# A change to a kernel

A Trainium2 kernel in raw Bass. Each change is traced through the code before it is run; then its result is given, and at the end why.

## The inputs

From the reference program:

~~~python
D_MODEL = 2048
BATCH = 1
SEQ = 256
DEPTH = 1
N_MEM = 256
BRANCH_W = 1024
N_BRANCH = 3
CHUNK = 128
SG_GROUPS = 8
SG_GROUP_W = BRANCH_W // SG_GROUPS
SSM_GROUP_W = 16
SSM_GROUPS = BRANCH_W // SSM_GROUP_W
SSM_STATE = 64
XA_HEADS = 4
XA_HEAD_DIM = BRANCH_W // XA_HEADS
N_IN = 7 * BRANCH_W + N_BRANCH * D_MODEL
EPS = 1e-6
DT_MIN = 1e-3
DT_MAX = 1e-1
EIG_CLIP = 1e-4
N_MIXERS = 2
GRID_W = 64
N_HEADS = 16
HEAD_DIM = D_MODEL // N_HEADS
WIN_H_MAX = 8
WIN_W = 16
CONV_WIDTH = 31
D_FF = 4 * D_MODEL
N_CONV_LAYERS = (DEPTH + N_MIXERS - 1) // N_MIXERS
N_NA_LAYERS = DEPTH // N_MIXERS
NORM_EPS = 1e-5
_drawn_inputs = setup_inputs
def setup_inputs(seed=0):
    out = dict(first_inputs(seed))
    for name, value in second_inputs(seed + 1).items():
        if name != "x":
            out[name + "_2"] = value
    return out
def setup_inputs(seed=0):
    import zlib
    import numpy as np
    out = dict(_drawn_inputs(seed))
    spreads = {}
    factors = {'mem_norm_g': 8.0,
     'sg_ln_g': 18.998,
     'sg_ln_b': 64.0,
     'ssm_a_re': 64.0,
     'ssm_a_im': 27.88,
     'ssm_log_dt': 28.112,
     'ssm_b_re': 38.296,
     'ssm_b_im': 38.296,
     'ssm_c_re': 37.992,
     'ssm_c_im': 38.536,
     'glu_w': 16.614,
     'glu_b': 64.0,
     'norm_mix_g_2': 6.061,
     'norm_ffn_g_2': 3.997,
     'final_norm_g_2': 7.809,
     'conv_b_pw1_2': 6.134,
     'conv_b_dw_2': 10.161,
     'conv_ln_g_2': 5.571,
     'conv_ln_b_2': 6.591,
     'conv_b_pw2_2': 4.078,
     'sg_b': 3.342}
    for name, (base, spread) in spreads.items():
        noise = np.random.default_rng([zlib.crc32(name.encode()), seed]).standard_normal(out[name].shape)
        drawn = base * np.exp(spread * noise) if base else spread * noise
        out[name] = __import__('jax').numpy.asarray(drawn.astype(out[name].dtype))
    for name, factor in factors.items():
        out[name] = (out[name] * factor).astype(out[name].dtype)
    return out
~~~

## The kernel

This version passes the check below. Parts that the changes do not touch are left out, as marked.

~~~python
import math
from contextlib import ExitStack
import numpy as np
import concourse.bass as bass
from concourse import mybir
F32 = mybir.dt.float32
F32R = mybir.dt.float32r
I32 = mybir.dt.int32
ALU = mybir.AluOpType
ACT = mybir.ActivationFunctionType
AX = mybir.AxisListType.X
T = 256
KB = 256
RAW, WN = 3, 4
CH = 1024
MAGIC = 12582912.0
C_OFF = {}
_n = 0
for _name, _w in (("pre", 16), ("memg", 16), ("post", 16), ("glub", 8), ("d", 8), ("mix", 16), ("ffn", 16),
                  ("fin", 16), ("bpw1", 32), ("bdw", 16), ("lng", 16), ("lnb", 16), ("bpw2", 16),
                  ("glng", 8), ("glnb", 8), ("wdw", 496), ("are", 32), ("aim", 32), ("ldt", 32), ("iota", 16)):
    C_OFF[_name] = (_n, _w)
    _n += _w
NCONST = _n
class Queue:
    def __init__(self, name, sem):
        self.name, self.sem, self.n, self.ops = name, sem, 0, []
    def do(self, fn, *waits):
        self.n += 1
        self.ops.append((waits, fn, (self.sem, 1)))
        return (self.sem, self.n)
    def dma(self, fn, sem, value, *waits):
        self.ops.append((waits, fn, (sem, 16)))
        return (sem, value)
    def plain(self, fn):
        self.ops.append(((), fn, None))
    def only_wait(self, *waits):
        self.ops.append((waits, None, None))
    def emit(self, eng):
        seen = {}
        def need(tok):
            sem, v = tok
            if seen.get(id(sem), 0) < v:
                eng.wait_ge(sem, v)
                seen[id(sem)] = v
        for waits, fn, inc in self.ops:
            for w in flat(waits):
                need(w)
            if fn is not None:
                ins = fn(eng, need)
                if inc is not None:
                    ins.then_inc(*inc)
def flat(x):
    if x is None:
        return
    if isinstance(x, list) or (isinstance(x, tuple) and (not x or isinstance(x[0], (tuple, list)) or x[0] is None)):
        for y in x:
            yield from flat(y)
    else:
        yield x
class Slots:
    def __init__(self, aps):
        self.aps, self.free, self.i = aps, [[] for _ in aps], -1
    def next(self):
        for _ in self.aps:
            self.i = (self.i + 1) % len(self.aps)
            if self.free[self.i] is not None:
                break
        free = self.free[self.i]
        assert free is not None
        self.free[self.i] = None
        return self.i, self.aps[self.i], free
class Pair:
    def __init__(self, both, n):
        self.hi, self.lo, self.tok = both[:, 0:n, :], both[:, n:2 * n, :], [None] * n
        self.both = both.rearrange("p (h n) t -> p h n t", h=2)
def hybrid(nc, a, out):
    with ExitStack() as ctx:
        _build(nc, a, out, ctx)
def _build(nc, a, out, ctx):
    def sem(name):
        return ctx.enter_context(nc.semaphore(name))
    ctx.enter_context(nc.sbuf_tensor("arena", [128, 212800 // 4], F32))
    base = 16512
    def at(name, off, n, dt=F32):
        return nc.alloc_sbuf_tensor_at(name, [128, n], dt, offset=base + off)[:, :]
# ... lines 87 to 99 left out
    def tiles(name, off, n, dt=F32):
        return at(name, off, n * T, dt).rearrange("p (n t) -> p n t", t=T)
# ... lines 102 to 104 left out
    Mf = tiles("Mf", o_M, 16)
# ... lines 106 to 116 left out
    Bs = at("Bs", o_F + 16 * K1, 2048).rearrange("p (r t n) -> p r t n", r=2, t=8)
    Cs = at("Cs", o_F + 24 * K1, 2048).rearrange("p (r k n) -> p r k n", r=2, k=32)
    tab = at("tab", o_F + 32 * K1, 2048).rearrange("p (s w k n) -> p s w k n", s=2, w=2, k=32)
    sq0 = tiles("sq0", o_YB, 16)
# ... lines 121 to 131 left out
    sgw = at("sgw", o_F, 1024).rearrange("p (g t) -> p g t", g=8)
    sgb = at("sgb", o_F + 4 * K1, 1024).rearrange("p (g t) -> p g t", g=8)
    qT = tiles("qT", o_X, 8)
    KT = tiles("KT", o_X + 8 * K1, 8)
    vn = at("vn", o_M, 2048).rearrange("p (c n) -> p c n", c=2)
    zb = tiles("zb", o_M + 8 * K1, 8)
# ... lines 138 to 144 left out
    bank = [ctx.enter_context(nc.psum_tensor(f"bank{i}", [128, 512], F32))[:, :] for i in range(8)]
    bfree = [[] for _ in range(8)]
# ... lines 147 to 150 left out
    sp = Queue("sp", sem("s_sp"))
    s_raw = [sem(f"s_raw{i}") for i in range(RAW)]
    def load(q, name, pairs, *waits):
        s = sem("s_" + name)
        for dst, src in pairs:
            tok = q.dma(lambda e, n, dst=dst, src=src: e.dma_start(dst, src), s, 16 * len(pairs), *waits)
        return tok
    def cv(name, i=0):
        off = C_OFF[name][0] + i
        return cst[:, off:off + 1]
    def cvs(name):
        off, w = C_OFF[name]
        return cst[:, off:off + w]
    def A(dst, src, func, *w, **kw):
        return act.do(lambda e, n: e.activation(dst, src, func, **kw), *w)
    def TT(dst, x, y, op, *w, q=None):
        return (q or dve).do(lambda e, n: e.tensor_tensor(dst, x, y, op), *w)
    def TS(dst, x, s1, s2, op0, op1, *w):
        if s2 is None:
            return dve.do(lambda e, n: e.tensor_scalar(dst, x, s1, None, op0), *w)
        return dve.do(lambda e, n: e.tensor_scalar(dst, x, s1, s2, op0, op1), *w)
    def STT(dst, x, s, y, op0, op1, *w):
        return dve.do(lambda e, n: e.scalar_tensor_tensor(dst, x, s, y, op0, op1), *w)
    def split(src, pair, t0, nt, waits, scale=None):
        hi, lo = pair.hi[:, t0:t0 + nt, :], pair.lo[:, t0:t0 + nt, :]
        kw = {} if scale is None else {"scale": scale}
        ta = A(hi, src, ACT.Copy, waits, **kw)
        if scale is None:
            td = TT(lo, src, hi.bitcast(F32), ALU.subtract, ta)
        else:
            td = STT(lo, src, scale, hi.bitcast(F32), ALU.mult, ALU.subtract, ta)
        for t in range(t0, t0 + nt):
            pair.tok[t] = [ta, td]
        return [ta, td]
    def comb(bk, done, dst, *w, scale=None):
        kw = {} if scale is None else {"scale": scale}
        ka = A(dst, bk[:, T:2 * T], ACT.Copy, done, *w, **kw)
        if scale is None:
            kd = TT(dst, dst, bk[:, 0:T], ALU.add, ka)
        else:
            kd = STT(dst, bk[:, 0:T], scale, dst, ALU.mult, ALU.add, ka)
        return kd, [ka, kd]
    chunks = []
    jobs = []
    def job(kind, w, idx, nch, acts, then):
        group((kind, w, idx, nch, acts, then))
    def group(*members, hooks={}):
        jobs.append(([(kind, nch, acts, then) for kind, w, idx, nch, acts, then in members], hooks))
        for c in range(members[0][3]):
            for kind, w, idx, nch, acts, then in members:
                chunks.append(w[idx, c, :, :])
# ... lines 202 to 205 left out
    state = {"split": 0, "dma": 0, "declared": False}
    def dma_chunk():
        c = state["dma"]
        if state["declared"] and c >= len(chunks):
            return
        s = c % RAW
        waits = [] if c < RAW else split_tok[c - RAW]
        dma_tok[c] = sp.dma(lambda e, n, c=c, s=s: e.dma_start(raw[:, s, :], chunks[c]),
                            s_raw[s], 16 * (c // RAW + 1), waits)
        state["dma"] += 1
    def split_chunk():
        c = state["split"]
        if c >= len(chunks):
            return
        r, s = c % RAW, c % WN
        free = pe_tok[c - WN] if c >= WN else None
        ta = A(wh[:, s, :], raw[:, r, :], ACT.Copy, dma_tok[c], free)
        on = pool if c in pool_chunks else dve
        td = TT(wl[:, s, :], raw[:, r, :], wh[:, s, :].bitcast(F32), ALU.subtract, dma_tok[c], ta, free, q=on)
        split_tok[c] = [ta, td]
        state["split"] += 1
        dma_chunk()
# ... lines 228 to 258 left out
    background = []
    def step():
        for g in list(background):
            try:
                next(g)
            except StopIteration:
                background.remove(g)
    def drain():
        while background:
            step()
    def run_jobs():
        c = 0
        b = 0
        for entry in jobs:
            if callable(entry):
                entry()
                continue
            members, hooks = entry
            bs = []
            for m in members:
                n = 2 if m[0] == "M" else 1
                bs.append([(b + x) % 4 for x in range(n)])
                b += n
            units = [(i, m) for i in range(members[0][1]) for m in range(len(members))]
            for u, (i, m) in enumerate(units):
                kind, nch, acts, then = members[m]
                while state["split"] < min(c + WN, len(chunks)):
                    split_chunk()
                s = c % WN
                first, last = i == 0, i == nch - 1
                waits = [split_tok[c]] + ([bfree[x] for x in bs[m]] if first else [])
                if kind != "M":
                    dst = bank[bs[m][0]]
                    pe_tok[c] = pe.do(lambda e, n, s=s, k0=8 * i, acts=acts, dst=dst, f=first, l=last, w=kind == "W":
                                      mm_tile(e, n, s, k0, acts, dst, f, l, w), *waits)
                else:
                    dsts = [bank[x] for x in bs[m]]
                    pe_tok[c] = pe.do(lambda e, n, s=s, k0=2 * i, acts=acts, dsts=dsts, f=first, l=last:
                                      mm_rows(e, n, s, k0, acts, dsts, f, l), *waits)
                c += 1
                if last:
                    if c < len(chunks) and state["split"] <= c + WN - 1:
                        split_chunk()
                    done = pe_tok[c - 1]
                    if kind == "T":
                        bfree[bs[m][0]] = then(bank[bs[m][0]][:, 0:T], done)
                    elif kind == "W":
                        bfree[bs[m][0]] = then(bank[bs[m][0]], done)
                    else:
                        for x, f in zip(bs[m], then([bank[x] for x in bs[m]], done)):
                            bfree[x] = f
                step()
                if u in hooks:
                    hooks[u]()
# ... lines 313 to 317 left out
    dma_chunk()
    t_x.append(x_load(sp, 2))
    dma_chunk()
    t_x.append(x_load(sp, 3))
    t_c = load(sp, "cst", [(cst[:, 16:NCONST], a["cst"][:, 16:NCONST])])
    t_ones = dve.do(lambda e, n: e.memset(ones, 1.0 / 2048))
    t_i0 = pool.do(lambda e, n: e.memset(ident, 0.0))
    t_id = pool.do(lambda e, n: e.affine_select(out=ident, in_=ident, compare_op=ALU.not_equal, fill=1.0, base=0,
                                                pattern=[[-1, 128]], channel_multiplier=1), t_i0)
    def tree(buf, n, w):
        tok = w
        while n > 1:
            n //= 2
            tok = TT(buf[:, 0:n, :], buf[:, 0:n, :], buf[:, n:2 * n, :], ALU.add, tok)
        return tok
    def mean_of(src, w, bk=7):
        return pe.do(lambda e, n: e.matmul(bank[bk][:, 0:T], ones, src, start=True, stop=True), w, t_ones, bfree[bk])
    def rstd_of(src, dst, eps, w, wd, bk=7, tm=None):
        tm = tm or mean_of(src, w, bk)
        te = TS(dst, bank[bk][:, 0:T], eps, None, ALU.add, None, tm, wd)
        bfree[bk] = [te]
        ts_ = A(dst, dst, ACT.Sqrt, te)
        return dve.do(lambda e, n: e.reciprocal(dst, dst), ts_)
    hp = Pair(Hr, 16)
    mp = Pair(Yr[:, 0:32, :], 16)
    hp0 = Pair(Yr[:, 0:32, :], 16)
    r_x, r_mem = Pb[1], Pb[0]
    def start_x():
        sq = []
        for i in range(4):
            for t in range(4 * i, 4 * i + 4):
                ka = A(hp0.hi[:, t, :], Xf[:, t, :], ACT.Copy, t_x[i], t_c0, scale=cv("pre", t))
                kd = STT(hp0.lo[:, t, :], Xf[:, t, :], cv("pre", t), hp0.hi[:, t, :].bitcast(F32), ALU.mult,
                         ALU.subtract, ka)
                hp0.tok[t] = [ka, kd]
            if i < 3:
                split_chunk()
        for i in range(4):
            sq.append(A(sq0[:, 4 * i:4 * i + 4, :], Xf[:, 4 * i:4 * i + 4, :], ACT.Square, t_x[i]))
        state["x_sum"] = tree(sq0, 16, sq)
    def scaled(buf, gname, rs, tr, pair, free=None):
        for t0 in range(0, 16, 2):
            tk = [STT(buf[:, t, :], buf[:, t, :], cv(gname, t), rs, ALU.mult, ALU.mult, tr, t_c)
                  for t in range(t0, t0 + 2)]
            split(buf[:, t0:t0 + 2, :], pair, t0, 2, [tk, free])
            yield
    def early():
        yield
        yield
        tr = rstd_of(sq0[:, 0, :], r_x, 1e-6, state["x_sum"], None)
        state["rx"] = tr
        t_mem = load(sp, "mem", [(Mf[:, :, :], a["memT"])])
        yield from scaled(Xf, "pre", r_x, tr, hp)
        t_BC = load(sp, "bc", [(Bs[:, :, :, :], a["BT"]), (Cs[:, :, :, :], a["CT"])])
        t_sg = load(sp, "sg", [(sgw[:, :, :], a["sgw"]), (sgb[:, :, :], a["sgb"])])
        state["bc"], state["sg"] = t_BC, t_sg
        state["x_done"] = [hp.tok[15], hp0.tok]
        sq = []
        for i in range(4):
            sq.append(A(sq0[:, 4 * i:4 * i + 4, :], Mf[:, 4 * i:4 * i + 4, :], ACT.Square, t_mem, tr))
            yield
        k = tree(sq0, 16, sq)
        yield
        tr = rstd_of(sq0[:, 0, :], r_mem, 1e-6, k, None)
        state["sq_done"] = tr
        background.append(s5_all())
        while "bx_done" not in state:
            yield
        yield from scaled(Mf, "memg", r_mem, tr, mp, state["bx_done"])
        state["mem_done"] = mp.tok[15]
    def s5_all():
        yield from s5_setup()
        yield from s5_main()
        yield from s5_gelu()
    TWO_PI = 2 * math.pi
    c1 = 6.28125
    c2 = float(np.float32(math.floor((TWO_PI - c1) * 2 ** 20) / 2 ** 20))
    c3 = float(np.float32(TWO_PI - c1 - c2))
    def reduce_angle(x, t, w):
        k = TS(t, x, 1 / TWO_PI, MAGIC, ALU.mult, ALU.add, w)
        k = TS(t, t, -MAGIC, None, ALU.add, None, k)
        yield
        for c in (c1, c2, c3):
            k = STT(x, t, -c, x, ALU.mult, ALU.add, k)
        yield
        return k
    def vexp(dst, x, t1, t2, w):
        k = TS(x, x, 88.7, -103.9, ALU.min, ALU.max, w)
        k = TS(t1, x, 1 / math.log(2), MAGIC, ALU.mult, ALU.add, k)
        k = TS(t1, t1, -MAGIC, None, ALU.add, None, k)
        yield
        k = STT(x, t1, -0.693359375, x, ALU.mult, ALU.add, k)
        k = STT(x, t1, 2.12194440e-4, x, ALU.mult, ALU.add, k)
        k2 = TS(t2, t1, 0.5, MAGIC, ALU.mult, ALU.add)
        k = TS(dst, x, 1 / 5040, None, ALU.mult, None, k)
        k2 = TS(t2, t2, -MAGIC, None, ALU.add, None, k2)
        yield
        for i, c in enumerate((1 / 720, 1 / 120, 1 / 24, 1 / 6, 0.5, 1.0)):
            k = STT(dst, dst, c, x, ALU.add, ALU.mult, k)
            if i == 0:
                k2 = TT(t1, t1, t2, ALU.subtract, k2)
            if i == 3:
                yield
        k = TS(dst, dst, 1.0, None, ALU.add, None, k)
        yield
        for t in (t1, t2):
# ... lines 424 to 427 left out
    V = lambda i: sv[:, i, :]
    s5 = {}
    def s5_setup():
        w = [state["sq_done"], state["x_done"]]
        k = TS(V(0), cvs("ldt"), 1.0, None, ALU.mult, None, w, t_c)
        k = yield from vexp(V(1), V(0), V(2), V(3), k)
        yield
        k = TS(V(4), cvs("are"), -1e-4, None, ALU.min, None, k)
        k = TT(V(5), V(4), V(1), ALU.mult, k)
        k = TT(V(6), cvs("aim"), V(1), ALU.mult, k)
        k = yield from vexp(V(7), V(5), V(2), V(3), k)
        yield
        k = yield from reduce_angle(V(6), V(2), k)
        k = TS(V(8), V(6), 16.0, None, ALU.mult, None, k)
        k = yield from reduce_angle(V(8), V(2), k)
        yield
        an = ang.rearrange("p (s k n) -> p s k n", s=2, k=32)
        io = cvs("iota")[:, None, :].broadcast_to((128, 32, 16))
        k1 = TT(an[:, 0, :, :], V(8)[:, :, None].broadcast_to((128, 32, 16)), io, ALU.mult, k)
        k = TT(an[:, 1, :, :], V(6)[:, :, None].broadcast_to((128, 32, 16)), io, ALU.mult, k)
        k = yield from reduce_angle(ang, angt, [k, k1])
        yield
        k = TS(ang, ang, 3.1415925, -3.1415925, ALU.min, ALU.max, k)
        ks = A(tab[:, :, 1, :, :], an, ACT.Sin, k)
        k = STT(angt, ang, -1.0, ang, ALU.mult, ALU.min, k)
        k = TS(angt, angt, math.pi / 2, None, ALU.add, None, k)
        kc = A(tab[:, :, 0, :, :], angt.rearrange("p (s k n) -> p s k n", s=2, k=32), ACT.Sin, k)
        yield
        lbr, lbi, lr, li = V(9), V(10), V(4), cvs("aim")
        k1 = TT(lbr, V(7), tab[:, 1, 0, :, 1], ALU.mult, ks, kc)
        k2 = TT(lbi, V(7), tab[:, 1, 1, :, 1], ALU.mult)
        k3 = TT(V(11), lr, lr, ALU.mult)
        k4 = TT(V(12), li, li, ALU.mult)
        k1 = TS(lbr, lbr, -1.0, None, ALU.add, None, k1)
        k3 = TT(V(11), V(11), V(12), ALU.add, k3, k4)
        k3 = dve.do(lambda e, n: e.reciprocal(V(11), V(11)), k3)
        yield
        a1 = TT(V(13), lbr, lr, ALU.mult, k1)
        a2 = TT(V(14), lbi, li, ALU.mult, k2)
        a3 = TT(V(15), lbi, lr, ALU.mult)
        a4 = TT(V(16), lbr, li, ALU.mult)
        a1 = TT(V(13), V(13), V(14), ALU.add, a1, a2)
        a3 = TT(V(15), V(15), V(16), ALU.subtract, a3, a4)
        a1 = TT(V(13), V(13), V(11), ALU.mult, a1, k3)
        a3 = TT(V(15), V(15), V(11), ALU.mult, a3)
        yield
        cr = V(13)[:, :, None].broadcast_to((128, 32, 32))
        ci = V(15)[:, :, None].broadcast_to((128, 32, 32))
        b1 = TT(ct[:, 0, :, :], Cs[:, 0, :, :], ci, ALU.mult, a3, state["bc"])
        yield
        b2 = TT(Cs[:, 0, :, :], Cs[:, 0, :, :], cr, ALU.mult, a1, b1)
        b3 = TT(ct[:, 1, :, :], Cs[:, 1, :, :], ci, ALU.mult)
        yield
        b4 = TT(Cs[:, 1, :, :], Cs[:, 1, :, :], cr, ALU.mult, b3)
        yield
        b5 = TT(Cs[:, 0, :, :], Cs[:, 0, :, :], ct[:, 1, :, :], ALU.subtract, b2, b3)
        yield
        b6 = STT(Cs[:, 1, :, :], Cs[:, 1, :, :], -1.0, ct[:, 0, :, :], ALU.mult, ALU.subtract, b4, b1)
        rk = TS(rr, V(7), 1.0, None, ALU.mult, None)
        s5["ready"] = [b5, b6, ks, kc, rk]
        s5["sv"] = [b5, b6, rk]
        state["s5_ready"] = True
        yield
    rr = cvs("ldt")
    av = {}
    u_tok = [None] * 8
    s5y = [None] * 8
    cs_free = [None, None]
    w_free = {"m": None, "n": None, "s": None, "p": None}
    def s5_tables(k):
        i = k % 2
        cs = wcs[i]
        def outer(dst, j, *w):
            d = dst.rearrange("p r (a b) -> p r a b", a=16)
            tok = []
            for r in range(2):
                x = tab[:, 0, r, k, :][:, :, None].broadcast_to((128, 16, 16))
                y = tab[:, 1, j, k, :][:, None, :].broadcast_to((128, 16, 16))
                tok.append(TT(d[:, r, :, :], x, y, ALU.mult, *w, q=pool))
            return tok
        p1 = outer(cs, 0, s5["ready"], cs_free[i])
# ... lines 509 to 521 left out
            def bu(e, n, tt=tt, q=q, bk=bk):
                for r in range(2):
                    ins = e.matmul(bank[bk][:, r * T:(r + 1) * T], Bs[32 * q:32 * q + 32, r, tt, :],
                                   uT[32 * q:32 * q + 32, tt, :], start=True, stop=True)
                return ins
# ... lines 527 to 554 left out
            def cy(k=k, q=q, tt=tt, n3=n3, n4=n4):
                def mm(e, n):
                    e.matmul(bank[6][32 * q:32 * q + 32, 0:T], Cs[:, 0, k, :], wn1[:, 0, :], start=True, stop=False)
                    return e.matmul(bank[6][32 * q:32 * q + 32, 0:T], Cs[:, 1, k, :], wn1[:, 1, :], start=False, stop=True)
                ty = pe.do(mm, n3, n4, bfree[6] if q == 0 else None)
                w_free["n"] = [ty]
                if q == 3:
                    s5y[tt] = STT(uT[:, tt, :], uT[:, tt, :], cv("d", tt), bank[6][:, 0:T], ALU.mult, ALU.add, ty)
                    bfree[6] = [s5y[tt]]
# ... lines 564 to 569 left out
    def s5_gelu():
        while "ya_done" not in state:
            yield
        for t in range(8):
            y = uT[:, t, :]
            si, s, fr = scr.next()
            k = A(s, y, ACT.Square, s5y[t], fr)
            yield
            k = TS(s, s, 0.044715, 1.0, ALU.mult, ALU.add, k)
            k = TT(s, s, y, ALU.mult, k)
            yield
            k = A(s, s, ACT.Tanh, k, scale=math.sqrt(2 / math.pi))
            yield
            k = STT(y, s, 1.0, y, ALU.add, ALU.mult, k)
            scr.free[si] = [k]
            yield
            s5y[t] = split(y, gp, t, 1, [k, state["ya_done"]], scale=0.5)
            yield
    def gated(bk, done, src_tok, other, pair, t, war=None):
        si, s, fr = scr.next()
        k0, rd = comb(bk, done, s, fr)
        k1 = A(s, s, ACT.Silu, k0)
        k3 = TT(s, s, other, ALU.mult, k1, src_tok)
        ks = split(s.rearrange("p (o t) -> p o t", o=1), pair, t, 1, [k3, war])
        scr.free[si] = ks
        return rd, ks
    def ev_bx(t):
        def f(bk, done):
            while "rx" not in state:
                step()
            k, rd = comb(bk, done, uT[:, t, :])
            u_tok[t] = TT(uT[:, t, :], uT[:, t, :], r_x, ALU.mult, k, state["rx"])
            return rd
        return f
    sums = small[:, 0:4].rearrange("p (c g) -> p c g", c=2)
    stat = small[:, 4:16]
    def ev_av(g):
        def f(bks, done):
            r = []
            for c in range(2):
                r.append([A(vn[:, c, g * 512:(g + 1) * 512], bks[c], ACT.Copy, done, state["mem_done"],
                            accum_out=sums[:, c, g:g + 1])])
            av[g] = r
            return r
        return f
    def spatial():
        def gen():
            yield
            tm = pool.do(lambda e, n: e.affine_select(out=sgw[:, :, :], in_=sgw[:, :, :], compare_op=ALU.is_ge, fill=0.0,
                                                      base=0, pattern=[[0, 8], [1, 128]], channel_multiplier=-1), state["sg"])
            st = [stat[:, 4 * c:4 * c + 4] for c in range(2)]
            k = []
            for c in range(2):
                k.append(TT(st[c][:, 0:1], sums[:, c, 0:1], sums[:, c, 1:2], ALU.add, av[0], av[1]))
            for c in range(2):
                k[c] = TS(st[c][:, 0:1], st[c][:, 0:1], -1.0 / 1024, None, ALU.mult, None, k[c])
            yield
            zf = zb.rearrange("p n t -> p (n t)")
            kv2 = [None, None]
            for c in range(2):
                k[c] = A(vn[:, c, :], vn[:, c, :], ACT.Identity, k[c], bias=st[c][:, 0:1])
                kv2[c] = A(zf[:, c * 1024:(c + 1) * 1024], vn[:, c, :], ACT.Square, k[c], accum_out=st[c][:, 1:2])
                yield
            for c in range(2):
                k[c] = TS(st[c][:, 1:2], st[c][:, 1:2], 1.0 / 1024, 1e-6, ALU.mult, ALU.add, kv2[c])
            yield
            for c in range(2):
                k[c] = A(st[c][:, 1:2], st[c][:, 1:2], ACT.Sqrt, k[c])
            yield
            for c in range(2):
                k[c] = dve.do(lambda e, n, c=c: e.reciprocal(st[c][:, 2:3], st[c][:, 1:2]), k[c])
            lb = TS(cvs("glnb"), cvs("glnb"), 2048.0, None, ALU.mult, None, t_c)
            yield
            vt = []
            for c in range(2):
                vt.append(A(vn[:, c, :], vn[:, c, :], ACT.Copy, k[c], scale=st[c][:, 2:3]))
                yield
            tb = [None] * 8
            for h in range(2):
                ks = pe.do(lambda e, n, h=h: e.matmul(bank[7], ones, sgw[:, 4 * h:4 * h + 4, :], start=True, stop=True),
                           tm, t_ones, bfree[7])
                yield
                for g in range(4 * h, 4 * h + 4):
                    tb[g] = STT(sgb[:, g, :], bank[7][:, (g % 4) * 128:(g % 4) * 128 + 128], cv("glnb", g), sgb[:, g, :],
                                ALU.mult, ALU.add, ks, lb, state["sg"])
                bfree[7] = [tb[4 * h + 3]]
                yield
            for g in range(8):
                bk = 7
                def z(e, n, g=g, bk=bk):
                    for c in range(2):
                        ins = e.matmul(bank[bk][:, c * 128:c * 128 + 128], vn[:, c, g * 128:g * 128 + 128],
                                       sgw[:, g, :], start=True, stop=True)
                    return ins
                tz = pe.do(z, vt, tm, bfree[bk])
                yield
                bb = sgb[:, g:g + 1, :].broadcast_to((128, 2, 128))
                k = STT(zb[:, g, :].rearrange("p (c t) -> p c t", c=2),
                        bank[bk][:, 0:T].rearrange("p (c t) -> p c t", c=2), cv("glng", g), bb, ALU.mult, ALU.add,
                        tz, kv2, tb[g])
                bfree[bk] = [k]
                av["z", g] = k
                yield
            state["sg_done"] = [k, tz]
        background.append(gen())
    def ev_au(t):
        def f(bk, done):
            si, s, fr = scr.next()
            k, rd = comb(bk, done, s, fr)
            k = TT(zb[:, t, :], zb[:, t, :], s, ALU.mult, k, av["z", t])
            scr.free[si] = [k]
            av["zu", t] = k
            return rd
        return f
    def ev_ag(t):
        def f(bk, done):
            r, ks = gated(bk, done, av["zu", t], zb[:, t, :], ya, t, state["kv_done"])
            state["zb_done"] = ks
            return r
        return f
    kv = {"K": [], "V": [], "q": []}
    def ev_k(t):
        def f(bk, done):
            k, rd = comb(bk, done, KT[:, t, :], state["x_done"], s5["sv"])
            kv["K"].append(k)
            return rd
        return f
    def ev_v(g):
        def f(bks, done):
            r = [[A(Vn[:, m, g * 512:(g + 1) * 512], bks[m], ACT.Copy, done, state["sg_done"])] for m in range(2)]
            kv["V"] += r
            return r
        return f
    def ev_q(t):
        def f(bk, done):
            k, rd = comb(bk, done, qT[:, t, :], state["x_done"], scale=1.0 / 16)
            kv["q"].append(k)
            return rd
        return f
    o_tok = [None] * 8
    def attention():
        def gen():
            pb_free = [None, None]
            pt_free = state["sg_done"]
            for h in range(4):
                pt = []
                for s in range(2):
                    bk = 7
                    def sc(e, n, h=h, s=s):
                        for d in range(2):
                            ins = e.matmul(bank[7][:, 0:T], qT[:, 2 * h + d, s * 128:s * 128 + 128], KT[:, 2 * h + d, :],
                                           start=d == 0, stop=d == 1)
                        return ins
                    ts_ = pe.do(sc, kv["K"], kv["q"], bfree[7])
                    P = Pb[s]
                    mx = stat[:, 4 * s:4 * s + 1]
                    sm = stat[:, 4 * s + 1:4 * s + 2]
                    yield
                    k = dve.do(lambda e, n, mx=mx: e.reduce_max(mx, bank[7][:, 0:T], AX), ts_, pb_free[s])
                    k = TS(mx, mx, -1.0, None, ALU.mult, None, k)
                    k = A(P, bank[7][:, 0:T], ACT.Exp, k, bias=mx, accum_out=sm)
                    bfree[7] = [k]
                    yield
                    k = dve.do(lambda e, n, sm=sm: e.reciprocal(sm, sm), k)
                    k = TS(P, P, sm, None, ALU.mult, None, k)
                    def tr(e, n, P=P):
                        for m in range(2):
                            ins = e.transpose(bank[7][:, 256 + m * 128:256 + m * 128 + 128], P[:, m * 128:m * 128 + 128], ident)
                        return ins
                    yield
                    k = pe.do(tr, k, t_id, bfree[7])
                    pb_free[s] = [k]
                    k = A(pT[:, :, s * 128:s * 128 + 128], bank[7][:, 256:512].rearrange("p (m t) -> p m t", m=2),
                          ACT.Copy, k, pt_free)
                    bfree[7] = [k]
                    pt.append(k)
                    yield
                last = []
                for d in range(2):
                    t = 2 * h + d
                    def pv(e, n, t=t):
                        for m in range(2):
                            ins = e.matmul(bank[7][:, 0:T], Vn[:, m, t * 128:t * 128 + 128], pT[:, m, :],
                                           start=m == 0, stop=m == 1)
                        return ins
                    k = pe.do(pv, pt, kv["V"], bfree[7])
                    last.append(k)
                    k = A(qT[:, t, :], bank[7][:, 0:T], ACT.Copy, k)
                    bfree[7] = [k]
                    o_tok[t] = k
                    yield
                pt_free = last
            state["att_done"] = [last, pb_free, k]
        background.insert(0, gen())
    def wait_attention():
        while o_tok[7] is None or "att_done" not in state:
            step()
    def ev_xg(t):
        def f(bk, done):
            r, ks = gated(bk, done, o_tok[t], qT[:, t, :], yx, t, state["att_done"])
            state["xg_done"] = ks
            return r
        return f
    gate = {}
    mg_tok = [None] * 16
    def ev_gate(t):
        def f(bk, done):
            si, s, fr = scr.next()
            k, rd = comb(bk, done, s, fr)
            gate[t] = (si, s, A(s, s, ACT.Tanh, k, scale=0.5))
            return rd
        return f
    def ev_branch(t, first):
        def f(bk, done):
            si, s, kg = gate[t]
            if first:
                k, rd = comb(bk, done, Mf[:, t, :], state["zb_done"])
                k = STT(Mf[:, t, :], s, 1.0, Mf[:, t, :], ALU.add, ALU.mult, k, kg)
                mg_tok[t] = k
                scr.free[si] = [k]
                return rd
            si2, s2, fr = scr.next()
            k, rd = comb(bk, done, s2, fr)
            k = STT(s2, s, 1.0, s2, ALU.add, ALU.mult, k, kg)
            k2 = TT(Mf[:, t, :], Mf[:, t, :], s2, ALU.add, k, mg_tok[t])
            scr.free[si] = [k]
            scr.free[si2] = [k2]
            mg_tok[t] = k2
            return rd
        return f
    mgp = Pair(Yr[:, 0:32, :], 16)
    def ev_branch_last(t):
        def f(bk, done):
            r = ev_branch(t, False)(bk, done)
            split(Mf[:, t:t + 1, :], mgp, t, 1, [mg_tok[t], state["yx_done"], state["glu_done"]], scale=0.5)
            return r
        return f
    def ev_glu(t):
        def f(bk, done):
            si, s, fr = scr.next()
            k0, rd = comb(bk, done, s, fr)
            k = TS(s, s, cv("glub", t), 0.5, ALU.add, ALU.mult, k0)
            k1 = A(s, s, ACT.Tanh, k)
            k2 = STT(uT[:, t, :], s, 1.0, uT[:, t, :], ALU.add, ALU.mult, k1, s5y[t])
            scr.free[si] = [k2]
            av["glu", t] = k2
            return rd
        return f
    def ev_bg(t):
        def f(bk, done):
            si, s, fr = scr.next()
            k0, rd = comb(bk, done, s, fr)
            k1 = A(s, s, ACT.Silu, k0)
            k3 = TT(s, s, uT[:, t, :], ALU.mult, k1, av["glu", t])
            ks = split(s.rearrange("p (o t) -> p o t", o=1), yb, t, 1, [k3, s5["work_done"]], scale=0.25)
            scr.free[si] = ks
            return rd
        return f
    W = a
    def call(fn):
        jobs.append(fn)
    def ensure(*keys):
        def f():
            while not all(k in state for k in keys):
                step()
        return f
    def mark_pe(name):
        def f():
            state[name] = [(pe.sem, pe.n)]
        return f
    group(*[("W", W["w_bx"], t, 2, hp0, ev_bx(t)) for t in range(4)])
    for t in range(4, 8):
        job("W", W["w_bx"], t, 2, hp0, ev_bx(t))
    pool_chunks.update(range(3, 32, 2))
    call(mark_pe("bx_done"))
    call(ensure("x_done"))
    for t in range(8):
        job("W", W["w_q"], t, 2, hp, ev_q(t))
    call(ensure("mem_done"))
    for g in range(2):
        job("M", W["w_av"], g, 8, hp, ev_av(g))
    call(spatial)
    call(ensure("s5_ready"))
    for t in range(8):
        job("W", W["w_k"], t, 2, mp, ev_k(t))
    call(ensure("sg_done"))
    for g in range(2):
        job("M", W["w_v"], g, 8, mp, ev_v(g))
    call(mark_pe("kv_done"))
    for t in range(8):
        job("W", W["w_au"], t, 2, hp, ev_au(t))
        job("W", W["w_ag"], t, 2, hp, ev_ag(t))
    call(attention)
    for t in range(16):
        job("W", W["w_g0"], t, 2, hp, ev_gate(t))
        job("W", W["w_b0"], t, 1, ya, ev_branch(t, True))
    call(mark_pe("ya_done"))
    call(ensure("att_done"))
    for t in range(8):
        job("W", W["w_xg"], t, 2, hp, ev_xg(t))
    for t in range(16):
        job("W", W["w_g2"], t, 2, hp, ev_gate(t))
        job("W", W["w_b2"], t, 1, yx, ev_branch(t, False))
    call(drain)
    call(mark_pe("yx_done"))
    for t in range(8):
        job("W", W["w_glu"], t, 1, gp, ev_glu(t))
    def after_glu():
        state["glu_done"] = [(pe.sem, pe.n)]
    call(after_glu)
    for t in range(8):
        job("W", W["w_bg"], t, 2, hp, ev_bg(t))
# ... lines 882 to 885 left out
    def square_sum(src, w, key, q=None):
        si, s, fr = scr2.next()
        k = A(s, src, ACT.Square, w, fr)
        dst = keep[key[1]]
        if acc.get(key) is None:
            k2 = TS(dst, s, 1.0, None, ALU.mult, None, k, acc.get(("free", key[1])))
        else:
            k2 = TT(dst, dst, s, ALU.add, k, acc[key])
        acc[key] = k2
        scr2.free[si] = [k2]
        return k
    f_tok = [None] * 16
    def ev_out(t):
        def f(bk, done):
            if t == 0:
                act.plain(lambda e, n: e.preload_act_table(ACT.Sqrt))
            si, s, fr = scr2.next()
            k, rd = comb(bk, done, s, fr, state["F_free"])
            k2 = square_sum(s, k, ("post", 0))
            f_tok[t] = A(F0[:, t, :], s, ACT.Copy, k, state["F_free"], scale=cv("post", t))
            scr2.free[si] = [f_tok[t], k2]
            return rd
        return f
    t_x2 = []
    def reload_x():
        state["F_free"] = [yb.tok, state["att_done"], s5["work_done"]]
        t_x2.append(load(sp, "xagain", [(Xf[:, :, :], a["xT"])], state["xg_done"]))
# ... lines 913 to 919 left out
        tr = rstd_of(keep[0], keep[1], 1e-6, acc["post", 0], None)
        sq, war = [], [(pe.sem, pe.n), mg_tok, mgp.tok]
# ... lines 922 to 931 left out
        def msum(e, n):
            for t in range(16):
                n(sq[t])
                ins = e.matmul(bank[7][:, 0:T], ones, F0[:, t, :], start=t == 0, stop=t == 15)
            return ins
        tm = pe.do(msum, bfree[7])
        tr = rstd_of(None, keep[3], 1e-5, None, None, tm=tm)
# ... lines 939 to 948 left out
    def ev_a(t):
        def f(bk, done):
            si, s, fr = scr2.next()
            conv_in[t] = (si, s, A(s, bk, ACT.Identity, done, fr, bias=cv("bpw1", t)))
            return [conv_in[t][2]]
        return f
    def ev_gt(t):
        def f(bk, done):
            if t == 0:
                state["hb"] = TS(hb, cvs("bpw1")[:, 16:32], 0.5, None, ALU.mult, None)
            si, s, fr = scr2.next()
            kt = A(s, bk, ACT.Tanh, done, fr, state["hb"], scale=0.5, bias=hb[:, t:t + 1])
            sa, sap, ka = conv_in[t]
            while t >= 4 and c_tok[t - 4] is None:
                step()
            pi, pad, pf = pads.next()
            if t < 4:
                z1 = dve.do(lambda e, n: e.memset(pad, 0.0), state["h1"], x_tok[15])
            else:
                z1 = None
            ku = STT(pad[:, 15:271], s, 1.0, sap, ALU.add, ALU.mult, kt, ka, pf, z1)
            scr2.free[si] = [ku]
            scr2.free[sa] = [ku]
            conv_in["u", t] = (pi, pad, ku)
            if t % 2:
                background.append(conv(t - 1))
            return [kt]
# ... lines 976 to 998 left out
    def halve_w():
        state["F1_free"] = [(pe.sem, pe.n), (dve.sem, dve.n), (act.sem, act.n)]
        state["wdw"] = TS(cvs("wdw"), cvs("wdw"), 0.5, None, ALU.mult, None, t_c)
# ... lines 1002 to 1008 left out
    def until(i):
        while c_tok[i] is None:
            step()
# ... lines 1012 to 1015 left out
        def msum(bk, src, t0, t1, waits, scale_last):
            def f(e, n):
                for t in range(t0, t1):
                    for x in flat(waits[t]):
                        n(x)
                    ins = e.matmul(bank[bk][:, 0:T], ones, src[:, t, :], start=t == 0, stop=t == scale_last)
                return ins
            return pe.do(f, t_ones, bfree[bk] if t0 == 0 else None)
        km = msum(7, Mf, 0, 14, c_tok, 13)
        km = A(mA, bank[7][:, 0:T], ACT.Copy, km, scale=2048.0 / (14 * 128))
        bfree[7] = [km]
        kc, ks = [None] * 16, [None] * 16
        def centre(t0, nt):
            m = Mf[:, t0:t0 + nt, :]
            k = TT(m, m, one(mA).broadcast_to((128, nt, T)), ALU.subtract, km, c_tok[t0:t0 + nt])
            k2 = A(F1[:, t0:t0 + nt, :], m, ACT.Square, k, state["F1_free"])
            for t in range(t0, t0 + nt):
                kc[t], ks[t] = k, k2
# ... lines 1034 to 1043 left out
        bfree[7] = [k1]
        k = TT(m2, m1, m1, ALU.mult, k1)
        k = STT(m2, bank[6][:, 0:T], 1e-5, m2, ALU.add, ALU.subtract, k2, k)
        bfree[6] = [k]
# ... lines 1048 to 1061 left out
        def f(bk, done):
            k = STT(Xf[:, t, :], bk[:, 0:T], cv("bpw2", t), Xf[:, t, :], ALU.add, ALU.add, done, x_tok[t])
            k = TT(Xf[:, t, :], Xf[:, t, :], bk[:, T:2 * T], ALU.add, k)
            x_tok[t] = k
            ka = A(h2.hi[:, t, :], Xf[:, t, :], ACT.Copy, k, scale=cv("ffn", t))
            kd = STT(h2.lo[:, t, :], Xf[:, t, :], cv("ffn", t), h2.hi[:, t, :].bitcast(F32), ALU.mult, ALU.subtract, ka)
            h2.tok[t] = [ka, kd]
            square_sum(Xf[:, t, :], k, ("ffn", 0))
            if t == 0:
                act.plain(lambda e, n: e.preload_act_table(ACT.Sqrt))
            return [k]
# ... lines 1073 to 1075 left out
    def pre_ffn():
        state["r_ffn"] = rstd_of(keep[0], keep[1], 1e-5, acc["ffn", 0], None)
    call(pre_ffn)
    hid = [Pair(Yr[:, 0:32, :], 16) for _ in range(4)]
    def ev_up(q, t):
        def f(bk, done):
            si, s, fr = scr2.next()
            k, rd = comb(bk, done, s, fr)
            k = TT(s, s, keep[1], ALU.mult, k, state["r_ffn"])
            k2 = STT(s, s, 0.0, s, ALU.max, ALU.mult, k)
            ks = split(s.rearrange("p (o t) -> p o t", o=1), hid[q], t, 1, [k2, state["war_hid"]])
            scr2.free[si] = ks
            return rd
        return f
    def ev_dn(q, t):
        def f(bk, done):
            k = TT(Xf[:, t, :], Xf[:, t, :], bk[:, 0:T], ALU.add, done, x_tok[t])
            k = TT(Xf[:, t, :], Xf[:, t, :], bk[:, T:2 * T], ALU.add, k)
            x_tok[t] = k
            if q == 3:
                square_sum(Xf[:, t, :], k, ("fin", 2))
            return [k]
        return f
    def mark():
        state["war_hid"] = [(pe.sem, pe.n)]
    for q in range(4):
        call(mark)
        for t in range(16):
            job("W", W["w_up"], 16 * q + t, 2, h2, ev_up(q, t))
        for t in range(16):
            job("W", W["w_dn"], 16 * q + t, 2, hid[q], ev_dn(q, t))
    s_out = sem("s_out")
    def finish():
        tr = rstd_of(keep[2], keep[3], 1e-5, acc["fin", 2], None)
        for i in range(4):
            for t in range(4 * i, 4 * i + 4):
                k = STT(Xf[:, t, :], Xf[:, t, :], cv("fin", t), keep[3], ALU.mult, ALU.mult, tr, x_tok[t])
            tok = sp.dma(lambda e, n, i=i: e.dma_start(out[:, 4 * i:4 * i + 4, :], Xf[:, 4 * i:4 * i + 4, :]),
                         s_out, 16 * (i + 1), k)
        sp.only_wait(tok)
    call(finish)
    state["declared"] = True
    start_x()
    background.append(early())
    run_jobs()
    drain()
    with nc.Block() as block:
        @block.sync
        def _(e):
            sp.emit(e)
        @block.gpsimd
        def _(e):
            pool.emit(e)
        @block.scalar
        def _(e):
            act.emit(e)
        @block.vector
        def _(e):
            dve.emit(e)
        @block.tensor
        def _(e):
            pe.emit(e)
def kernel(**x):
    import concourse.bacc as bacc
    from concourse.bass_utils import run_bass_kernel_spmd
    f = np.float32
    def cols(v):
        return np.asarray(v).reshape(-1, 128).T
    def tilesT(w):
        k, n = w.shape
        return np.ascontiguousarray(w.reshape(k // 1024, 8, 128, n // 128, 128).transpose(3, 0, 2, 1, 4)
                                    .reshape(n // 128, k // 1024, 128, 1024))
    def tilesM(w):
        k, n = w.shape
        return np.ascontiguousarray(w.reshape(k // 256, 2, 128, n // 512, 512).transpose(3, 0, 2, 1, 4)
                                    .reshape(n // 512, k // 256, 128, 1024))
    def actT(v):
        return np.ascontiguousarray(v[0].reshape(256, 16, 128).transpose(2, 1, 0))
    x = {k: np.asarray(v) for k, v in x.items()}
    pg = lambda v: v.reshape(32, 2, 64).transpose(1, 2, 0).reshape(128, 32)
    ldt = np.ascontiguousarray(np.broadcast_to(x["ssm_log_dt"][0][:, None], (64, 64)))
    wdw = x["conv_w_dw_2"][0].reshape(31, 16, 128).transpose(2, 1, 0).reshape(128, 496)
    parts = {
# ... lines 1159 to 1161 left out
        "bdw": cols(x["conv_b_dw_2"][0]), "lng": cols(x["conv_ln_g_2"][0]), "lnb": cols(x["conv_ln_b_2"][0]),
        "bpw2": cols(x["conv_b_pw2_2"][0]), "wdw": wdw, "glng": cols(x["sg_ln_g"][0]), "glnb": cols(x["sg_ln_b"][0]), "are": pg(x["ssm_a_re"][0]), "aim": pg(x["ssm_a_im"][0]),
        "ldt": pg(ldt), "iota": np.ascontiguousarray(np.broadcast_to(np.arange(16, dtype=f), (128, 16))),
    }
    cst = np.ascontiguousarray(np.concatenate([parts[k] for k in C_OFF], axis=1))
    BT = np.zeros((128, 2, 8, 128), f)
    CT = np.zeros((128, 2, 32, 32), f)
# ... lines 1169 to 1193 left out
    aps = {k: nc.dram_tensor(f"in_{k}", v.shape, mybir.dt.from_np(v.dtype), kind="ExternalInput").ap()
           for k, v in arrays.items()}
    out = nc.dram_tensor("out_y", (128, 16, 256), F32, kind="ExternalOutput").ap()
# ... lines 1197 to 1201 left out
~~~

## The check

Each version is built for the chip and then run in the instruction-level simulator with its race detector on. The run must end, and the outputs must be finite and agree with the reference within bounds. A version can fail by a data race, a semaphore race, a deadlock, NaN or inf, wrong values, a read of memory that it has not written, or a refusal by the build. The simulator fills memory that was never written with NaN and refuses most reads of bytes that still belong to an earlier tile.

## Change 1, to the kernel above

~~~diff
--- before.py
+++ after.py
@@ -361,20 +361,37 @@
                   for t in range(t0, t0 + 2)]
             split(buf[:, t0:t0 + 2, :], pair, t0, 2, [tk, free])
             yield
+    t_mem = [None] * 4
+    def more_loads():
+        for i in range(4):
+            yield
+            t_mem[i] = load(sp, f"mem{i}", [(Mf[:, 4 * i:4 * i + 4, :], a["memT"][:, 4 * i:4 * i + 4, :])])
+            yield
+        bc = []
+        for r in range(2):
+            bc.append(load(sp, f"b{r}", [(Bs[:, r, :, :], a["BT"][:, r, :, :])]))
+            yield
+            yield
+            bc.append(load(sp, f"c{r}", [(Cs[:, r, :, :], a["CT"][:, r, :, :])]))
+            yield
+            yield
+        state["bc"] = bc
+        g1 = load(sp, "sgw", [(sgw[:, :, :], a["sgw"])])
+        yield
+        yield
+        state["sg"] = [g1, load(sp, "sgb", [(sgb[:, :, :], a["sgb"])])]
     def early():
         yield
         yield
         tr = rstd_of(sq0[:, 0, :], r_x, 1e-6, state["x_sum"], None)
         state["rx"] = tr
-        t_mem = load(sp, "mem", [(Mf[:, :, :], a["memT"])])
         yield from scaled(Xf, "pre", r_x, tr, hp)
-        t_BC = load(sp, "bc", [(Bs[:, :, :, :], a["BT"]), (Cs[:, :, :, :], a["CT"])])
-        t_sg = load(sp, "sg", [(sgw[:, :, :], a["sgw"]), (sgb[:, :, :], a["sgb"])])
-        state["bc"], state["sg"] = t_BC, t_sg
         state["x_done"] = [hp.tok[15], hp0.tok]
         sq = []
         for i in range(4):
-            sq.append(A(sq0[:, 4 * i:4 * i + 4, :], Mf[:, 4 * i:4 * i + 4, :], ACT.Square, t_mem, tr))
+            while t_mem[i] is None:
+                yield
+            sq.append(A(sq0[:, 4 * i:4 * i + 4, :], Mf[:, 4 * i:4 * i + 4, :], ACT.Square, t_mem[i], tr))
             yield
         k = tree(sq0, 16, sq)
         yield
@@ -473,6 +490,8 @@
         yield
         cr = V(13)[:, :, None].broadcast_to((128, 32, 32))
         ci = V(15)[:, :, None].broadcast_to((128, 32, 32))
+        while "bc" not in state:
+            yield
         b1 = TT(ct[:, 0, :, :], Cs[:, 0, :, :], ci, ALU.mult, a3, state["bc"])
         yield
         b2 = TT(Cs[:, 0, :, :], Cs[:, 0, :, :], cr, ALU.mult, a1, b1)
@@ -613,37 +632,13 @@
             return r
         return f
     def spatial():
-        def gen():
-            yield
+        def bias():
+            while "sg" not in state:
+                yield
             tm = pool.do(lambda e, n: e.affine_select(out=sgw[:, :, :], in_=sgw[:, :, :], compare_op=ALU.is_ge, fill=0.0,
                                                       base=0, pattern=[[0, 8], [1, 128]], channel_multiplier=-1), state["sg"])
-            st = [stat[:, 4 * c:4 * c + 4] for c in range(2)]
-            k = []
-            for c in range(2):
-                k.append(TT(st[c][:, 0:1], sums[:, c, 0:1], sums[:, c, 1:2], ALU.add, av[0], av[1]))
-            for c in range(2):
-                k[c] = TS(st[c][:, 0:1], st[c][:, 0:1], -1.0 / 1024, None, ALU.mult, None, k[c])
-            yield
-            zf = zb.rearrange("p n t -> p (n t)")
-            kv2 = [None, None]
-            for c in range(2):
-                k[c] = A(vn[:, c, :], vn[:, c, :], ACT.Identity, k[c], bias=st[c][:, 0:1])
-                kv2[c] = A(zf[:, c * 1024:(c + 1) * 1024], vn[:, c, :], ACT.Square, k[c], accum_out=st[c][:, 1:2])
-                yield
-            for c in range(2):
-                k[c] = TS(st[c][:, 1:2], st[c][:, 1:2], 1.0 / 1024, 1e-6, ALU.mult, ALU.add, kv2[c])
-            yield
-            for c in range(2):
-                k[c] = A(st[c][:, 1:2], st[c][:, 1:2], ACT.Sqrt, k[c])
-            yield
-            for c in range(2):
-                k[c] = dve.do(lambda e, n, c=c: e.reciprocal(st[c][:, 2:3], st[c][:, 1:2]), k[c])
             lb = TS(cvs("glnb"), cvs("glnb"), 2048.0, None, ALU.mult, None, t_c)
             yield
-            vt = []
-            for c in range(2):
-                vt.append(A(vn[:, c, :], vn[:, c, :], ACT.Copy, k[c], scale=st[c][:, 2:3]))
-                yield
             tb = [None] * 8
             for h in range(2):
                 ks = pe.do(lambda e, n, h=h: e.matmul(bank[7], ones, sgw[:, 4 * h:4 * h + 4, :], start=True, stop=True),
@@ -654,23 +649,59 @@
                                 ALU.mult, ALU.add, ks, lb, state["sg"])
                 bfree[7] = [tb[4 * h + 3]]
                 yield
-            for g in range(8):
-                bk = 7
-                def z(e, n, g=g, bk=bk):
-                    for c in range(2):
-                        ins = e.matmul(bank[bk][:, c * 128:c * 128 + 128], vn[:, c, g * 128:g * 128 + 128],
-                                       sgw[:, g, :], start=True, stop=True)
-                    return ins
-                tz = pe.do(z, vt, tm, bfree[bk])
+            state["sg_bias"] = [tm, tb]
+        def gen():
+            while 1 not in av or "sg_bias" not in state:
                 yield
-                bb = sgb[:, g:g + 1, :].broadcast_to((128, 2, 128))
-                k = STT(zb[:, g, :].rearrange("p (c t) -> p c t", c=2),
-                        bank[bk][:, 0:T].rearrange("p (c t) -> p c t", c=2), cv("glng", g), bb, ALU.mult, ALU.add,
-                        tz, kv2, tb[g])
-                bfree[bk] = [k]
-                av["z", g] = k
+            tm, tb = state["sg_bias"]
+            st = [stat[:, 4 * c:4 * c + 4] for c in range(2)]
+            k = []
+            for c in range(2):
+                k.append(TT(st[c][:, 0:1], sums[:, c, 0:1], sums[:, c, 1:2], ALU.add, av[0], av[1]))
+            for c in range(2):
+                k[c] = TS(st[c][:, 0:1], st[c][:, 0:1], -1.0 / 1024, None, ALU.mult, None, k[c])
+            yield
+            zf = zb.rearrange("p n t -> p (n t)")
+            kv2 = [None, None]
+            for c in range(2):
+                k[c] = A(vn[:, c, :], vn[:, c, :], ACT.Identity, k[c], bias=st[c][:, 0:1])
+                kv2[c] = A(zf[:, c * 1024:(c + 1) * 1024], vn[:, c, :], ACT.Square, k[c], accum_out=st[c][:, 1:2])
                 yield
+            for c in range(2):
+                k[c] = TS(st[c][:, 1:2], st[c][:, 1:2], 1.0 / 1024, 1e-6, ALU.mult, ALU.add, kv2[c])
+            yield
+            for c in range(2):
+                k[c] = A(st[c][:, 1:2], st[c][:, 1:2], ACT.Sqrt, k[c])
+            yield
+            for c in range(2):
+                k[c] = dve.do(lambda e, n, c=c: e.reciprocal(st[c][:, 2:3], st[c][:, 1:2]), k[c])
+            yield
+            vt = []
+            for c in range(2):
+                vt.append(A(vn[:, c, :], vn[:, c, :], ACT.Copy, k[c], scale=st[c][:, 2:3]))
+                yield
+            halves = [bfree[7], bfree[7]]
+            tz = [None] * 8
+            for g in range(9):
+                if g < 8:
+                    o = 256 * (g % 2)
+                    def z(e, n, g=g, o=o):
+                        for c in range(2):
+                            ins = e.matmul(bank[7][:, o + c * 128:o + c * 128 + 128], vn[:, c, g * 128:g * 128 + 128],
+                                           sgw[:, g, :], start=True, stop=True)
+                        return ins
+                    tz[g] = pe.do(z, vt, tm, halves[g % 2])
+                if g:
+                    g0, o = g - 1, 256 * ((g - 1) % 2)
+                    k = STT(zb[:, g0, :].rearrange("p (c t) -> p c t", c=2),
+                            bank[7][:, o:o + 256].rearrange("p (c t) -> p c t", c=2), cv("glng", g0),
+                            sgb[:, g0:g0 + 1, :].broadcast_to((128, 2, 128)), ALU.mult, ALU.add, tz[g0], kv2, tb[g0])
+                    halves[g0 % 2] = [k]
+                    av["z", g0] = k
+                yield
+            bfree[7] = halves
             state["sg_done"] = [k, tz]
+        background.append(bias())
         background.append(gen())
     def ev_au(t):
         def f(bk, done):
@@ -845,10 +876,10 @@
     call(ensure("x_done"))
     for t in range(8):
         job("W", W["w_q"], t, 2, hp, ev_q(t))
+    call(spatial)
     call(ensure("mem_done"))
     for g in range(2):
         job("M", W["w_av"], g, 8, hp, ev_av(g))
-    call(spatial)
     call(ensure("s5_ready"))
     for t in range(8):
         job("W", W["w_k"], t, 2, mp, ev_k(t))
@@ -1117,6 +1148,7 @@
     state["declared"] = True
     start_x()
     background.append(early())
+    background.append(more_loads())
     run_jobs()
     drain()
     with nc.Block() as block:
~~~

### Trace

1. Hunks, in order.
- `more_loads` replaces three loads by ten: four `Mf` quarters, `Bs`/`Cs` by `r`, `sgw`, `sgb`, each with its own semaphore. `early` squares each quarter on `t_mem[i]`.
- `s5_setup` spins until `"bc"` is in `state`.
- `spatial` is split into `bias()` (`sgw`, `sgb`, `glnb`, bank 7) and `gen()` (statistics, `vn`, `zb`, bank 7).
- The z loop now alternates two 256-column halves of `bank[7]` through `halves`, with the evacuation one trip behind.
- `call(spatial)` moves before `ensure("mem_done")`.
- `background.append(more_loads())` follows `early()`.

2. Loads. Does every reader still find its data written? Step 1 only yields in both generators. `more_loads` issues the `Mf` quarters at steps 2, 4, 6 and 8, `b0` at 9, `c0` at 11, `b1` at 13, `c1` at 15, `sgw` at 17 and `sgb` at 19. `early` runs `rstd_of` at step 3, spends eight yields in `scaled`, and reaches `x_done` at step 11, when all four `t_mem` entries exist. Each quarter load carries one pair, so `load` returns value 16 on a fresh semaphore. The square of quarter `i` waits on `t_mem[i]` and `tr`, and covers the same `4 * i:4 * i + 4` tiles. The slices `a["BT"][:, r, :, :]` match the `(128, 2, 8, 128)` array. Seven more semaphores are created, each incremented by one DMA only, so no wait can be met by another DMA's engine increments.

3. `Bs` and `Cs`. `state["bc"]` is now a list of four tokens, set only when all four exist. `b1` waits on the whole list, and the `while "bc" not in state` spin precedes it. `flat` walks a list of tuples. `Bs` readers are in `s5_main`, partly left out; `s5["ready"]` holds `b5`, which follows `b1`, so the printed `outer` call inherits the four loads. The remaining waits of `bu` are not printed.

4. Can the spins stall the build? `ensure("s5_ready")` and `ensure("sg_done")` keep calling `step()`. `more_loads` waits on nothing, `bias` waits only for `"sg"`, and `gen` waits for `av[1]` and `"sg_bias"`. `av[1]` is set by the second `w_av` job, which precedes `ensure("sg_done")`. Every emitted wait names a token from an operation already queued, so the queues form no cycle through these additions.

5. `bias` now begins earlier. Could its bank 7 use cross `early`'s? `ks` is queued, then `yield`, and the `sgb` STTs come on the next step; `bfree[7]` is updated only after them. A `mean_of` queued in that gap would see stale `bfree[7]`. The last `rstd_of` in `early` comes at about step 16: squares at 11 to 14, tree, then mean. Before `call(spatial)` lie 16 `w_bx` units and 16 `w_q` units, each with a `step()`, so at least 32 steps. That mean is already queued with `bfree[7] = [te]`, and `ks` waits on it. The gap is therefore empty of `early`. `gen` cannot enter its z loop before `state["sg_bias"]`, set after the second half. `attention` is appended after `sg_done`.

6. `bias` operands: the `affine_select` on `sgw` waits on both loads in `state["sg"]`; `ks` waits `tm`; the STT on `sgb` waits `ks` and `lb`. All SBUF for the Pool engine, so it never touches PSUM. `st`, `vn` and `zf` keep their original waits in `gen`: the sums wait on `av[0]` and `av[1]`, and `kv2` waits on the centred `vn`. `tz` is a list in `sg_done`, which `flat` accepts.

7. The z loop by hand. At entry `bfree[7] = [tb[7]]`, so `halves` holds that twice.
- `g = 0`: PE writes columns 0..255, waiting `vt, tm, [tb[7]]`; no evacuation.
- `g = 1`: `tz[1] = pe.do(z, vt, tm, halves[1])`, still `[tb[7]]`; PE writes columns 256..511. Then `STT` for `g0 = 0` reads columns 0..255 on VectorE, waiting `tz[0], kv2, tb[0]`.
- `g = 2`: PE writes columns 0..255 waiting on the `g0 = 0` evacuation; STT for `g0 = 1` reads 256..511.
- `g = 4`: waits on evacuation 2; STT 3 reads the other half.
- `g = 7`: waits on evacuation 5; STT 6 reads columns 0..255 after `tz[6]`.
- `g = 8`: only STT for `g0 = 7`, columns 256..511.
Byte by byte, each half is protected: a write to a half waits on its previous reader.

8. Is the bank protected as well? A `[128, 512]` float32 tensor is 2 KiB per partition, exactly one bank, so both halves are in bank 7, and both accesses span all four quadrants. Take `z(1)` against STT 0: `z(1)` does not wait on STT 0, and STT 0 waits on `tz[0]`, not `tz[1]`. PE order places `z(1)` after `z(0)` but says nothing about VectorE. The same holds for `z(2)` and STT 1, up to `z(7)` and STT 6. The Trainium skill's PSUM page says that a TensorE write and a VectorE read on one bank and quadrant at once raise `PSUM_COLLISION`, even at disjoint columns, with no arbitration. The removed loop used `tz = pe.do(z, vt, tm, bfree[bk])` with `bfree[bk] = [k]` after every STT, which serialized exactly this pair; `halves` drops that wait.

9. Could other queued work order them? A job's matmul between `z(0)` and `z(1)` on PE may delay `z(1)`, but its waits concern `split_tok` and banks 0..3, not STT 0. A split on VectorE queued after STT 0 could order a later PE tile, and so a later `z`, by accident; STT 0 itself is queued after `z(1)`, whose PE predecessors were all traced earlier. Nothing traced before `z(1)` can wait on STT 0. The pair is therefore unordered by construction, and likewise for each later trip.

10. Accumulation bits: each z matmul is `start=True, stop=True`, so clearing the bank's bits in the other half loses no data. That part closes.

11. Weighing. The loads, generator spins and early bias work close on their tokens. The remaining fault is the two-half scheme in bank 7: PE writes one half while VectorE may read the other, with no semaphore between. Overlap in time depends on the schedule, but the missing order is certain. The forecast is a data race of the PSUM bank kind, first possible at `z(1)` against the evacuation of `g0 = 0`. The doubt left is whether this pair is met closely enough, or judged by bank rather than by bytes.

Verdict before the run: it fails with a data race (chance of passing: 30 in 100).

### Result

The version failed with a data race.

~~~text
PsumBankConflict: PSUM bank conflict (core 0): DVE READ(bank7) and the earlier PE WRITE(bank7) both use PSUM bank 7, partitions 0-31, and nothing orders them: the earlier instruction is PE instruction #868 and engine DVE is only synchronized with PE instructions through #848.
Prior Instruction I-13467 :  PE Matmult out=[dt.float32@bank7_set+384:[[512, 128], [1, 128]]] in=[dt.float32@sgw_82_set+128:[[1024, 128], [1, 128]], dt.float32@vn_86_set+1152:[[2048, 128], [1, 128]]] start_tensor_calc=True stop_tensor_calc=True tile_size=(128, 128) tile_position=(0, 0)  update:S[s_pe]++1
Current Instruction I-6805 : DVE TensorScalarPtr wait:S[s_pe]>=66 out=[dt.float32@zb_87_set:[[2048, 128], [1, 256]]] in=[dt.float32@bank7_set:[[512, 128], [1, 256]], dt.float32@cst_56_set+208:[[832, 128], [1, 1]], dt.float32@sgb_83_set:[[1024, 128], [0, 2], [1, 128]]] op0=AluOpType.mult reverse0=False op1=AluOpType.add reverse1=False apply_transpose=False is_tensor_scalar_addr=False is_scalar_tensor_tensor=True is_tensor_tensor_scan=False negate_second_output=False  update:S[s_dve]++1
~~~

## Trying a fix

Step 8 found it. PE #868 is `z(1)`: `bank7+384`, `vn+1152` give `g = 1`, `c = 1`. The DVE instruction reading `bank7`, writing `zb+0` with `cst+208`, is the evacuation of `g0 = 0`, synchronized with PE only through #848.

~~~diff
--- before.py
+++ after.py
@@ -681,24 +681,24 @@
                 vt.append(A(vn[:, c, :], vn[:, c, :], ACT.Copy, k[c], scale=st[c][:, 2:3]))
                 yield
-            halves = [bfree[7], bfree[7]]
-            tz = [None] * 8
-            for g in range(9):
-                if g < 8:
-                    o = 256 * (g % 2)
-                    def z(e, n, g=g, o=o):
+            for h in range(4):
+                def z(e, n, h=h):
+                    for g in (2 * h, 2 * h + 1):
+                        o = 256 * (g % 2)
                         for c in range(2):
                             ins = e.matmul(bank[7][:, o + c * 128:o + c * 128 + 128], vn[:, c, g * 128:g * 128 + 128],
                                            sgw[:, g, :], start=True, stop=True)
-                        return ins
-                    tz[g] = pe.do(z, vt, tm, halves[g % 2])
-                if g:
-                    g0, o = g - 1, 256 * ((g - 1) % 2)
+                    return ins
+                tz = pe.do(z, vt, tm, bfree[7])
+                yield
+                halves = []
+                for g0 in (2 * h, 2 * h + 1):
+                    o = 256 * (g0 % 2)
                     k = STT(zb[:, g0, :].rearrange("p (c t) -> p c t", c=2),
                             bank[7][:, o:o + 256].rearrange("p (c t) -> p c t", c=2), cv("glng", g0),
-                            sgb[:, g0:g0 + 1, :].broadcast_to((128, 2, 128)), ALU.mult, ALU.add, tz[g0], kv2, tb[g0])
-                    halves[g0 % 2] = [k]
+                            sgb[:, g0:g0 + 1, :].broadcast_to((128, 2, 128)), ALU.mult, ALU.add, tz, kv2, tb[g0])
+                    halves.append(k)
                     av["z", g0] = k
+                bfree[7] = halves
                 yield
-            bfree[7] = halves
             state["sg_done"] = [k, tz]
         background.append(bias())
~~~

PE fills both halves in four matmuls, and both evacuations wait on the last of them; the next pair waits on both evacuations. Thus bank 7 has one engine at a time, over four rounds. Each matmul sets `start=True`, but nothing accumulates across them. The gap between `tz` and the new `bfree[7]` is one yield, with no other printed user of bank 7 in it. A fault in the moved loads or left-out lines is the remaining risk. Chance of passing: 86 in 100.

The patched version passed the check.

The pass bears the cause and the patch out, without a run on a chip. It is a cure: each `z` after the first waits on both evacuations of the pair before, and both evacuations of a pair wait on that pair's last matmul. Given up is the evacuation one trip behind the writes, an overlap the bank does not allow. The two halves, the split loads and the early `bias` stay; no run tested those alone.

## Why change 1 failed

A PE access and a DVE access to one PSUM bank and quadrant must be ordered, as the Trainium skill's PSUM page states. Before change 1, `bfree[bk] = [k]` after each STT held back the next `z`, and each STT waited on its own `tz`.

A chip would be harmed too where the two overlap: the page records error 1004 and wrong data in colliding reads. Not run on a chip.

The trace in hindsight. The forecast of the trace was right, and step 8 decided it. Step 9 rightly adds that STT 0 is queued after `z(1)`, so `z(1)` as written had no token of it to wait on.

The counts hold: loads issued at steps 2 to 19, seven added semaphores, 32 units before `spatial`, and the halves on trips 0 to 8.

Step 5 is false in "`attention` is appended after `sg_done`": `background.insert(0, gen())` puts it at the front. The order after `sg_done` stands.

The result settles the doubt in step 11: the check judges by bank and partitions, not by bytes. Step 3 left the waits of `bu` open, and step 5 does not check which bank `bu` uses as `bk`, since those lines are left out. The patched version passed with those lines and the moved loads unchanged.

To carry over. When a change double-buffers halves of one PSUM bank between TensorE writes and VectorE reads, check that each write is ordered against reads of the other half too, because disjoint columns of one bank and quadrant still collide.
